# A change to a kernel

A Trainium2 kernel in raw Bass. Each change is traced through the code before it is run; then its result is given, and at the end why.

## The inputs

From the reference program:

~~~python
D_MODEL = 1024
BATCH = 1
SEQ = 256
DEPTH = 2
N_EVEN = (DEPTH + 1) // 2
N_ODD = DEPTH // 2
MLSTM_HEADS = 4
MLSTM_HEAD_DIM = 128
MLSTM_W = MLSTM_HEADS * MLSTM_HEAD_DIM
MLSTM_CHUNK = 128
CONV_K = 4
NSA_HEADS = 8
NSA_GROUPS = 2
NSA_HPG = NSA_HEADS // NSA_GROUPS
NSA_HEAD_DIM = 64
NSA_W = NSA_HEADS * NSA_HEAD_DIM
NSA_KV_W = NSA_GROUPS * NSA_HEAD_DIM
CMP_LEN = 32
CMP_STRIDE = 16
CMP_HIDDEN = 128
SEL_BLOCK = 64
SEL_TOPK = 16
WINDOW = 512
Q_BLOCK = 128
ROPE_THETA = 500000.0
ROPE_DIM = NSA_HEAD_DIM // 4
EVEN_MIX_W = MLSTM_W + NSA_W
MLSTM_SPLITS = (MLSTM_W,) * 5 + (MLSTM_HEADS, MLSTM_HEADS)
NSA_SPLITS = (NSA_W,) + (NSA_KV_W,) * 6 + (3 * NSA_HEADS, NSA_W)
MLSTM_COLS = sum(MLSTM_SPLITS)
NSA_COLS = sum(NSA_SPLITS)
EVEN_IN_COLS = MLSTM_COLS + NSA_COLS
HGRN_HEADS = 8
HGRN_HEAD_DIM = 128
HGRN_W = HGRN_HEADS * HGRN_HEAD_DIM
HGRN_CHUNK = 64
ODD_IN_COLS = 4 * HGRN_W
EPS = 1e-6
NEG = -1e30
DEPTH_2 = 1
N_META = 16
BLOCK = 128
HEAD_DIM = 64
D_FF = 2816
def setup_inputs(seed=0):
    out = dict(first_inputs(seed))
    for name, value in second_inputs(seed + 1).items():
        if name != "x":
            out[name + "_2"] = value
    return out
def setup_inputs(seed=0):
    import zlib
    import numpy as np
    out = dict(_drawn_inputs(seed))
    spreads = {}
    factors = {'mlstm_conv_b': 8.0,
     'mlstm_head_norm': 8.0,
     'nsa_q_norm': 8.0,
     'nsa_k_norm': 8.0,
     'cmp_k_pos': 8.0,
     'cmp_v_pos': 3.322,
     'hgrn_head_norm': 4.989,
     'ffn1_norm_2': 7.26,
     'mix_norm_2': 4.452,
     'rwkv_w_up_2': 4.806,
     'rwkv_k_k_2': 200.0,
     'rwkv_k_a_2': 3.846,
     'rwkv_lnx_w_2': 195.586,
     'rwkv_lnx_b_2': 194.794,
     'ffn2_norm_2': 27.916,
     'final_norm_2': 22.902}
    for name, (base, spread) in spreads.items():
        noise = np.random.default_rng([zlib.crc32(name.encode()), seed]).standard_normal(out[name].shape)
        drawn = base * np.exp(spread * noise) if base else spread * noise
        out[name] = __import__('jax').numpy.asarray(drawn.astype(out[name].dtype))
    for name, factor in factors.items():
        out[name] = (out[name] * factor).astype(out[name].dtype)
    return out
~~~

## The kernel

This version passes the check below. Parts that the changes do not touch are left out, as marked.

~~~python
from contextlib import ExitStack
import numpy as np
import concourse.bass as bass
from concourse import mybir
F32 = mybir.dt.float32
F32R = mybir.dt.float32r
BF16 = mybir.dt.bfloat16
U32 = mybir.dt.uint32
ALU = mybir.AluOpType
ACT = mybir.ActivationFunctionType
AX = mybir.AxisListType
P = 128
D = 1024
KT = D // P
T = 256
TM = 16
TT = T + TM
# ... lines 18 to 23 left out
SLOTS = 4
# ... lines 25 to 32 left out
H_UNITS = 32
# ... lines 34 to 38 left out
U_C = U_E + C_AFTER
U_EO = U_E + E_UNITS + C_UNITS
U_H = U_EO + KT
U_HO = U_H + H_UNITS
U_F1 = U_HO + KT
U_P = U_F1 + GU_UNITS + DN_UNITS
U_PO = U_P + P_UNITS
# ... lines 46 to 51 left out
ATT_AT = {j: p for p, j in enumerate((18, 19, 20, 21, 22, 23, 25, 27, 28))}
CMP_AT = {19: 0, 21: 1}
ML_AT = {j: m for m, j in enumerate(range(29, 34))}
EO_HALVES = ((4, 5, 6, 7), (0, 1, 2, 3))
PO_HALVES = ((0, 1, 2, 3), (4, 5, 6, 7))
# ... lines 57 to 63 stand in the diff
V_LOWS = tuple(V_LOW_AT.values())
P_RWKV = [12, 13, 4, 5, 6, 7, 0, 1, 2, 3] + [None] * 12 + [8, 9, 10, 11]
P_STICK = [None] * 10 + [(n, j) for j in range(4) for n in "qkv"] + [None] * 4
P_OWNER = "".join("a" if t is None else "v" for t in P_RWKV)
P_Z = {12: 0, 15: 1, 18: 2, 21: 3}
P_VT = {13: 0, 16: 1, 19: 2, 22: 3}
G_E = 0
G_EO = G_E + E_UNITS
G_H = G_EO + KT
G_HO = G_H + H_UNITS
G_F1 = G_HO + KT
G_P = G_F1 + GU_UNITS + KT
# ... lines 76 to 79 left out
MM_BANKS = 4
def chunk_bank(c):
    return (2, 3, 6, 7)[c]
def drained(owner, g):
    return OWNER[:g + 1].count(owner)
# ... lines 85 to 87 left out
    at, out = 0, {}
# ... lines 89 to 106 left out
def constants():
# ... lines 108 to 119 left out
    def rope(pos):
        half = 8
# ... lines 122 to 181 left out
    at = [0]
# ... lines 183 to 206 left out
    for half in EO_HALVES:
# ... lines 208 to 227 left out
    for half in PO_HALVES:
# ... lines 229 to 274 left out
    x_t = f["x"][0].T.reshape(KT, P, T).transpose(1, 0, 2)
    meta_t = f["meta_tokens_2"].T.reshape(KT, P, TM).transpose(1, 0, 2)
    x_in = np.concatenate([meta_t, x_t], 2)
    return {"stream": stream, "vec": vec, "row": row, "mat": mat, "cst": constants(),
            "x": np.ascontiguousarray(x_in, np.float32)}
# ... lines 280 to 289 stand in the diff
        "kk_raw", "kk_n2", "cum", "cum_x", "bonus_in", "g_in", "bonus_out"),
}
def groups_at(b):
    return (0, 1, 2) if b < TM else (0, 1)
def level_count(li, g):
# ... lines 295 to 297 left out
NORMS = ("norm0", "norm1", "ffn1", "mix", "ffn2", "final")
LATE = ("ffn1", "ffn2")
TINY = 2e-38
SUMMED = {"norm0": 7, "norm1": 5, "ffn1": 7, "mix": 5, "ffn2": 7, "final": 5}
def sums_up_to(tag):
    return sum(SUMMED[n] - 1 for n in NORMS[:NORMS.index(tag) + 1])
def used_by(g):
    if G_E <= g < G_E + E_UNITS:
        return even_unit(g - G_E) + 1
    for g0, u0 in ((G_EO, U_EO), (G_PO, U_PO)):
        if g0 <= g < g0 + KT:
            return u0 + 4 + (g - g0) // 2 + 1
    for g0, u0, n in ((G_H, U_H, H_UNITS), (G_HO, U_HO, KT),
                      (G_F1, U_F1, GU_UNITS), (G_P, U_P, P_UNITS), (G_F2, U_F2, GU_UNITS)):
        if g0 <= g < g0 + n:
            return u0 + (g - g0) + 1
    g0, u0 = (G_F1, U_F1) if g < G_P else (G_F2, U_F2)
    m = g - g0 - GU_UNITS
    return u0 + GU_UNITS + (FT * (m + 1) - 1) // KT + 1
def program(nc, stream, vec_d, row_d, mat_d, cst_d, x_d, out_d):
    with ExitStack() as ctx:
# ... lines 319 to 321 left out
        def S(name):
            for engine, names in ONCE.items():
                if name in names:
                    name = engine + "_once"
            if name not in sems:
                sems[name] = ctx.enter_context(nc.semaphore(name))
            return sems[name]
        def once(name):
            for names in ONCE.values():
                if name in names:
                    return S(name), names.index(name) + 1
# ... lines 333 to 335 left out
        aH = sb("aH", [P, KT, TT], F32R)
        aL = sb("aL", [P, KT, TT], F32R)
# ... lines 338 to 341 left out
        mixT = sb("mixT", [P, KT, TT], at=own)
        own.close()
        fxH = sb("fxH", [P, KT, TT], F32R)
        fxL = sb("fxL", [P, KT, TT], F32R)
# ... lines 346 to 349 left out
        eps = sb("eps", [P, 6])
# ... lines 351 to 355 left out
        ps = ctx.enter_context(nc.psum_tensor("ps", [P, 8, 512], F32))
# ... lines 357 to 405 left out
        fQ = sb("fQ", [P, 8, T], at=hg)
        fZ = mixT[:, :, TM:TT]
# ... lines 408 to 410 left out
        dif = sb("dif", [P, 2, 8 * T], at=hg)
# ... lines 412 to 459 left out
        tailV = tail[:, 256:320]
        mx.close()
        def late_tile(m):
            return ps[:, 4 + m % 2, 0:T]
# ... lines 464 to 470 stand in the diff
            at = CST[name]
            return cst[0:rows, at:at + n] if at < CST1 else cst1[0:rows, at - CST1:at - CST1 + n]
        def mid(ap, n):
            return ap.unsqueeze(1).broadcast_to([ap.shape[0], n, ap.shape[-1]])
        def end(ap, n):
            return ap.unsqueeze(2).broadcast_to([ap.shape[0], ap.shape[1], n])
        def in_order(eng, own):
            n = {}
            def step(ins, sem=own):
                key = next((e for e, names in ONCE.items() if sem in names), sem)
                n[key] = n.get(key, 0) + 1
                assert key == sem or once(sem)[1] == n[key], sem
                ins.then_inc(S(sem), 1)
                eng.wait_ge(S(sem), n[key])
# ... lines 485 to 487 left out
        def _(sp):
# ... lines 489 to 506 left out
            for k in range(0, KT, 2):
                sp.wait_ge(S("norm_h"), (len(NORMS) - 1) * KT + k + 2)
# ... lines 509 to 511 left out
        def _(pool):
            def low(s, u):
                pool.wait_ge(S("w_high"), u + 1)
                nc.gpsimd.tensor_tensor(wlo[:, s, :], ring[:, s, :], whi[:, s, :].bitcast(F32),
                                        ALU.subtract).then_inc(S("w_split"), 1)
# ... lines 517 to 526 left out
            def decays(lev):
# ... lines 528 to 535 left out
                nc.gpsimd.tensor_tensor(d[:, :, :, b:], cv[:, :, :, b:], ends, ALU.subtract).then_inc(S("lev_d"), 1)
# ... lines 537 to 554 left out
            for j in range(20, H_UNITS):
                if j in DECAYS_AT:
                    decays(DECAYS_AT[j])
                if j in V_LOWS:
                    pool.wait_ge(S("w_split"), U_H + j)
# ... lines 560 to 569 left out
        def _(pe):
            def mm(out, lhsT, rhs, start=True, stop=True):
                return nc.tensor.matmul(out, lhsT, rhs, start=start, stop=stop, skip_group_check=True)
            def mm3(out, l_high, l_low, r_high, r_low, start, stop):
                mm(out, l_high, r_high, start, False)
                mm(out, l_high, r_low, False, False)
                return mm(out, l_low, r_high, False, stop)
            def weights(u):
                pe.wait_ge(S("w_split"), u + 1)
                return [w[:, u % SLOTS, :].rearrange("p (k n) -> p k n", n=P) for w in (whi, wlo)]
            def bank(g):
                if g >= MM_BANKS:
# ... lines 582 to 592 stand in the diff
                xh, xl = acts(tag)
                parts = [weights(u + j) + [bank(g + j)] for j in range(2)]
                for k in range(KT):
                    pe.wait_ge(S(ready[0]), ready[1] + k + 1)
                    for wh, wl, b in parts:
                        m = mm3(ps[:, b, 0:TT - t0], wh[:, k, :], wl[:, k, :], xh[:, k, t0:TT], xl[:, k, t0:TT],
                                k == 0, k == KT - 1)
                        if k == KT - 1:
                            m.then_inc(S("w_used"), 1)
            def token_pair(u, g, ready):
# ... lines 603 to 605 left out
                wh, wl = [w[:, u % SLOTS:u % SLOTS + 2, :] for w in (whi, wlo)]
                for tt in range(2):
                    for k in range(KT):
                        pe.wait_ge(S(ready[0]), ready[1] + k + 1)
# ... lines 610 to 612 left out
                m.then_inc(S("w_used"), 2)
# ... lines 614 to 630 left out
            def even_in():
                ready = ("norm_h", 0)
# ... lines 633 to 677 left out
            def doubled():
                pe.wait_ge(S("drained_a"), drained("a", G_E + E_KC + 1))
# ... lines 680 to 683 left out
            def compress():
                pe.wait_ge(S("xc_ready"), 10)
                for kind in range(2):
                    for half in range(2):
                        wh, wl = weights(U_C + 2 * kind + half)
# ... lines 689 to 692 left out
                        m.then_inc(S("w_used"), 1)
            def small_columns():
                pe.wait_ge(S("consts_in"), 64)
                pe.wait_ge(S("drained_a"), drained("a", G_E + E_SMALL))
# ... lines 697 to 718 left out
            def forget_sums():
# ... lines 720 to 722 left out
                mm(ps[:, 4, 4:8], C("ones"), gl[:, 3, 0:4], False, True).then_inc(S("bcum"), 1)
# ... lines 724 to 745 left out
            def mlstm_back(h):
                pe.wait_ge(S("mlstm_st"), h + 1)
                if h == 0:
                    pe.wait_ge(S("att_o"), 8)
                    pe.wait_ge(S("drained_v"), drained("v", G_E + E_V + 3))
# ... lines 751 to 758 left out
            def head_squares():
                pe.wait_ge(*once("mh_sq"))
                for h in range(4):
                    m = mm(ps[:, 4 + h, 0:T], C("ones"), rs[:, h, :])
                m.then_inc(S("mh_ss"), 1)
            def compressed_scores():
# ... lines 765 to 771 left out
                m.then_inc(S("cmp_s"), 1)
# ... lines 773 to 812 left out
            def outputs(p):
# ... lines 814 to 820 left out
                for turn in range(qt + 1):
                    t = p if p < 4 else 4 + 2 * (p - 4) + turn
                    pe.wait_ge(S("att_pt"), t + 1)
                    for n, (kind, st, g) in enumerate(blocks(p, turn)):
                        m = mm(ps[64 * g:64 * g + 64, 7, 0:P], vsw[:, kind, st, 64 * g:64 * g + 64], pt[:, t % 2, n * P:(n + 1) * P],
# ... lines 826 to 834 stand in the diff
                        wh, wl = weights(U_EO + 4 * h + m)
                        b = bank(G_EO + m) if h == 0 else (G_EO + m) % MM_BANKS
                        for i in range(2):
                            for n, k in enumerate(half):
                                pe.wait_ge(S("mix_split"), 4 * h + n + 1)
                                last = mm3(ps[:, b, i * T:(i + 1) * T], wh[:, 4 * i + n, :], wl[:, 4 * i + n, :],
                                           fxH[:, k, TM:TT], fxL[:, k, TM:TT], h == 0 and i == 0 and n == 0, h == 1 and n == 3)
                            if h == 0 and m == 1 and i == 0:
                                head_squares()
                        last.then_inc(S("w_used"), 1)
# ... lines 845 to 851 stand in the diff
                        feature_tile(U_H + j, G_H + j, TM, ready)
                    if j in LEVEL_AT:
                        level(LEVEL_AT[j])
            def level(lev):
                q = qkl[:, lev % 2, :].rearrange("p (h t w) -> p h t w", h=8, t=2)
                pe.wait_ge(S("lev_qk"), lev + 1)
                if lev < 8:
                    for j in range(16):
                        h, tt = j // 2, j % 2
                        key = q[:, h, tt, :] if lev else fK[:, h, tt * P:(tt + 1) * P]
                        query = q[:, h, tt, :] if lev else fQ[:, h, tt * P:(tt + 1) * P]
                        if lev and j % 4 == 0:
                            pe.wait_ge(S("lev_a"), 4 * (lev - 1) + j // 4 + 1)
                        m = mm(ps[:, 4 + j // 4, (j % 4) * P:(j % 4 + 1) * P], key, query)
                        if j % 4 == 3:
                            m.then_inc(S("lev_s"), 1)
                else:
                    for h in range(8):
                        if h % 4 == 0:
                            pe.wait_ge(S("lev_a"), 4 * 7 + h // 4 + 1)
                        m = mm(ps[:, 4 + h // 4, (h % 4) * P:(h % 4 + 1) * P], q[:, h, 0, :], q[:, h, 1, :])
# ... lines 873 to 896 stand in the diff
                def gate_up(it, f4):
                    for j in range(2 * f4, 2 * f4 + 2):
                        pe.wait_ge(S("w_split"), it * 8 + (u0 + j + 1))
                        pe.wait_ge(S("drained_v"), it * 8 + (d0 + j - 3))
                        s = (u0 + j) % SLOTS
                        for k in range(KT):
                            at = slice(k * P, (k + 1) * P)
                            m = mm3(ps[:, (g0 + j) % MM_BANKS, 0:TT - c0], whi[:, s, at], wlo[:, s, at], xh[:, k, c0:TT], xl[:, k, c0:TT],
                                    k == 0, k == KT - 1)
                        m.then_inc(S("w_used"), 1)
                if tag == "ffn1":
                    pe.wait_ge(S("meta_lo"), KT)
                feature_pair(u0, g0, c0, ("norm_h", NORMS.index(tag) * KT), tag)
                norm(tag, TT - c0)
# ... lines 911 to 917 left out
                for m in range(KT):
                    b = bank(g0 + GU_UNITS + m)
                    for k in range(FT):
                        n = m * FT + k
                        u = u0 + GU_UNITS + n // KT
                        if n % KT == 0:
                            wh, wl = weights(u)
                        if m == 0:
                            pe.wait_ge(S("drained_v"), d0 + 2 * k + 2)
                        last = mm3(ps[:, b, 0:TT - c0], wh[:, n % KT, :], wl[:, n % KT, :], fH[:, k, c0:TT], fL[:, k, c0:TT],
                                   k == 0, k == FT - 1)
                        if n % KT == KT - 1:
                            last.then_inc(S("w_used"), 1)
            def mixed(h, m):
                wh, wl = weights(U_PO + 4 * h + m)
                b = (G_PO + m) % MM_BANKS
                for i in range(2):
                    for n, k in enumerate(PO_HALVES[h]):
                        pe.wait_ge(S("mix_split"), 2 * KT + 4 * h + n + 1)
                        last = mm3(ps[:, b, i * T:(i + 1) * T], wh[:, 4 * i + n, :], wl[:, 4 * i + n, :],
                                   aH[:, k, TM:TT], aL[:, k, TM:TT], h == 0 and i == 0 and n == 0, h == 1 and n == 3)
                last.then_inc(S("w_used"), 1)
# ... lines 940 to 943 left out
                    feature_tile(U_P + j, G_P + j, 0, ("norm_h", 3 * KT))
# ... lines 945 to 954 left out
            def decay_rates():
# ... lines 956 to 958 left out
                m.then_inc(S("lora_w"), 1)
            def learning_rates():
# ... lines 961 to 963 left out
                m.then_inc(S("lora_a"), 1)
            def key_lengths():
# ... lines 966 to 969 left out
                m.then_inc(S("kk_ss"), 1)
            def stick_logits(m):
                pe.wait_ge(S("drained_a"), drained("a", G_P + 11 + 3 * m))
# ... lines 973 to 981 left out
                for lo, hi in ((0, 128), (272, 400), (416, 432)):
                    for e in range(2):
                        last = mm(ps[:, 4 + e, lo:hi], ident_bf[:], notyet_bf[:, 0:hi - lo], False, False)
                last.then_inc(S("sb_z"), 1)
            def stick_values(j, g):
                pe.wait_ge(S("drained_a"), drained("a", g))
# ... lines 988 to 992 left out
            def stick_sums(m):
                pe.wait_ge(S("sb_sp"), m + 1)
                for e in range(2):
# ... lines 996 to 1001 left out
                    last = mm(z[:, 416:432], C("nge"), s[:, 416:432], False, True)
                last.then_inc(S("sb_rest"), 1)
            def stick_outputs(m):
# ... lines 1005 to 1008 left out
                for lo, a0, a1, k in ((0, 0, 272, 0), (128, 272, 416, 1), (256, 416, 432, 2)):
                    for e in range(2):
                        at = (2 * m + e) * 64
                        last = mm(ps[64 * e:64 * e + 64, 7, lo:272], sbvt[:, k, at:at + 64], zA[:, e, a0:a1], k == 0, k == 2)
                last.then_inc(S("sb_av"), 1)
            def rwkv():
# ... lines 1015 to 1036 left out
                pe.wait_ge(S("drained_v"), drained("v", G_P + P_UNITS - 1))
# ... lines 1038 to 1122 left out
                for c in range(4):
# ... lines 1124 to 1128 left out
                    for j in whole:
                        for a in range(2):
                            hh, h = slice((2 * j + a) * 64, (2 * j + a) * 64 + 64), 8 * p + 2 * j + a
                            k0, k1 = [tokb[halves[e], w, p * 512:(p + 1) * 512][:, hh] for w in range(2)]
# ... lines 1133 to 1190 left out
                m.then_inc(S("bonus"), 1)
# ... lines 1192 to 1198 left out
                m.then_inc(S("g_out"), 1)
# ... lines 1200 to 1221 left out
        def _(act):
            step, act_n = in_order(act, "act_step")
            def func(out, in_, f, sem="act_step", **kw):
                step(nc.scalar.activation(out, in_, f, **kw), sem)
            LOG_EXP = "natural_log_exp_and_others"
            EXP_TANH = "exp_and_others"
            def square(tag, k, c0, n):
                if tag in LATE:
                    act.wait_ge(S("resid_x"), LATE.index(tag) * KT + k + 1)
                    func(acts(tag)[0][:, k, TM:TT], late_tile(k), ACT.Identity, "norm_hi", scale=V(tag, k))
                elif tag != "norm0":
                    act.wait_ge(S(before_norm[tag][0]), before_norm[tag][1] + k + 1)
                func(sq_sum(tag, n) if k == 0 and tag != "norm0" else sq[:, k, 0:n], xT[:, k, c0:c0 + n], ACT.Square, "norm_sq")
            def meta_high():
                for k in range(KT):
                    func(acts("ffn1")[0][:, k, 0:TM], xT[:, k, 0:TM], ACT.Identity, "meta_hi", scale=V("ffn1", k))
            def norm(tag, n):
                act.wait_ge(S("norm_ss"), NORMS.index(tag) + 1)
                func(rstd[:, 0:n], ps[:, 7, 0:n], ACT.Ln, scale=1.0 / D, bias=eps[:, 0:1])
                func(rstd[:, 0:n], rstd[:, 0:n], ACT.Exp, "norm_rstd", scale=-0.5)
                if tag == "norm0":
                    high(1)
                if tag in ("norm0", "norm1", "mix"):
# ... lines 1245 to 1254 stand in the diff
                    act.wait_ge(S(f"x_in{k // 2}"), 16)
                    square("norm0", k, TM, T)
                high(0)
                act.wait_ge(S("setup"), 6)
# ... lines 1259 to 1263 left out
            def squares_behind(tag, u0, n_units, g0, c0, n):
                nc.scalar.preload_act_table_set(LOG_EXP)
                k = 0
                for u in range(u0, u0 + n_units):
                    while k < KT and used_by(g0 + k) <= u + 1:
                        square(tag, k, c0, n)
# ... lines 1270 to 1277 left out
            def ahead(u, it=0):
                if u + SLOTS >= N_UNITS:
                    return
                v = u + SLOTS
                act.wait_ge(S("w_used"), it * 8 + (u + 1))
                high(v, it)
            def high(v, it=0):
                act.wait_ge(S(f"w_ready{v % SLOTS}"), it * (8 // SLOTS * 16) + 16 * (v // SLOTS + 1))
                nc.scalar.activation(whi[:, v % SLOTS, :], ring[:, v % SLOTS, :], ACT.Copy).then_inc(S("w_high"), 1)
# ... lines 1287 to 1289 left out
            before_norm = {"norm1": ("drained_v", drained("v", G_EO - 1)), "ffn1": ("drained_v", drained("v", G_HO - 1)),
                           "mix": ("drained_v", drained("v", G_F1 + GU_UNITS - 1)), "ffn2": ("drained_v", drained("v", G_PO - 1)),
                           "final": ("drained_v", drained("v", G_F2 + GU_UNITS - 1))}
            def drain(g, out, width=T, bias=None, rows=P):
                act.wait_ge(S("w_used"), used_by(g))
                kw = {"bias": bias} if bias is not None else {}
                func(out, ps[0:rows, g % MM_BANKS, 0:width], ACT.Identity, "drained_a", **kw)
            def even_in():
# ... lines 1298 to 1306 left out
                for j in range(E_UNITS):
                    if E_QK <= j < E_QK + 8:
                        convolved(j)
                    elif E_OWNER[j] == "a":
                        drain(G_E + j, dst[j], bias=V("ev_b", j))
# ... lines 1312 to 1315 left out
                    last = ATT_AT.get(j) == 8
# ... lines 1317 to 1328 left out
                    if j == 25:
                        act.wait_ge(S("drained_v"), drained("v", G_E + E_QK + 7))
# ... lines 1331 to 1341 left out
            def memory_out():
# ... lines 1343 to 1346 left out
                act.wait_ge(*once("mh_ss"))
# ... lines 1348 to 1351 left out
                for h in range(4):
                    act.wait_ge(S("mix_x"), h + 5)
                    func(fxH[:, h, TM:TT], ps[:, 4 + h, 0:T], ACT.Copy, "mix_hi")
            def convolved(j):
                g, m = G_E + j, j - E_QK
                now = ps[:, g % MM_BANKS, 0:T]
                act.wait_ge(S("w_used"), used_by(g))
# ... lines 1359 to 1405 left out
            def mlstm(m):
# ... lines 1407 to 1411 left out
                if m < 4:
# ... lines 1413 to 1417 left out
                    func(mE[:, m % 2, T:T + P], ps[:, 5, T:T + P], ACT.Exp, "mlstm_e", scale=-1.0,
                         bias=gl[:, 5, 4 + m:5 + m])
            def weighted(p, turn):
# ... lines 1421 to 1424 left out
                func(pt[:, t % 2, :], ps[:, 6, :], ACT.Copy, "att_pt")
            def attend(p):
                if p >= 1:
                    for turn in range(1 if p <= 4 else 2):
                        weighted(p, turn)
                if p < 8:
                    nk = P * (p // 4 + 1)
                    act.wait_ge(S("att_max"), p + 1)
                    for g in range(2):
                        for kind in range(2):
                            func(prob[:, p % 2, g, kind * T:kind * T + nk], ps[:, 4 + g, kind * T:kind * T + nk], ACT.Exp, "att_exp",
                                 bias=pst[:, p % 2, 0, 2 * g + kind:2 * g + kind + 1],
# ... lines 1437 to 1443 stand in the diff
                    ahead(U_H + j)
                    act.wait_ge(S("w_used"), used_by(G_H + j))
                    if j < H_Q:
                        func(now, now, ACT.Tanh, "f_th", scale=0.5, bias=V("fp_b", j))
                    elif j < H_Z0:
                        if j >= 11:
                            gate_tanh(j - H_Q)
                    elif j == H_Z0 or j >= H_Z1:
                        m = 0 if j == H_Z0 else j - H_Z1 + 1
                        func(now, now, ACT.Identity, bias=V("z_b", m))
                        func(fZ[:, m, :], now, ACT.Tanh, "z_th", scale=0.5)
# ... lines 1455 to 1458 left out
            def logarithms(part):
                gates, keys = [ps[:, 4 + 2 * i:6 + 2 * i, :].rearrange("p a b -> p (a b)") for i in range(2)]
                half = lambda t, i: t[:, 4 * i:4 * i + 4, :].rearrange("p a b -> p (a b)")
                if part == 0:
                    nc.scalar.preload_act_table_set(LOG_EXP)
                    act.wait_ge(S("drained_v"), drained("v", G_H + 7))
# ... lines 1465 to 1479 left out
            def powers(levels):
                for lev in [n + 1 for n in levels]:
                    b = (LEVELS + (P,))[lev - 1]
                    d, o = [t.rearrange("p (n w) -> p n w", w=2 * b) for t in (dif[:, (lev - 1) % 2, :], qkl[:, lev % 2, :])]
# ... lines 1484 to 1489 left out
                    else:
                        cv = fC.rearrange("p (n w) -> p n w", w=2 * b)
                        act.wait_ge(S("lev_qk"), lev - 1)
                        for n in range(8):
                            func(o[:, n, 0:b], fLK[:, n, 0:b], ACT.Exp, "lev_e" if n == 7 else "act_step", bias=cv[:, n, b - 1:b])
                        func(d[:, :, b:], cv[:, :, b:], ACT.Exp, "lev_e")
# ... lines 1496 to 1511 stand in the diff
                    ahead(u0 + 2 * f4, it)
                    act.wait_ge(S("ffn_gate"), it * 4 + (first + f4 + 1))
                    act.wait_ge(S("drained_v"), it * 8 + (d0 + 2 * f4 + 1 - 8))
                    nc.scalar.activation(fth[:, f4, c0:TT], ps[:, (g0 + 2 * f4) % MM_BANKS, 0:TT - c0], ACT.Tanh,
                                         scale=0.5).then_inc(S("ffn_th"), 1)
                    ahead(u0 + 2 * f4 + 1, it)
# ... lines 1518 to 1523 left out
            def mixer_in():
                def lora():
                    act.wait_ge(S("drained_v"), drained("v", G_P + 1))
                    func(pr[0:32, 12, 1:1 + TT], pr[0:32, 12, 1:1 + TT], ACT.Tanh, "lora_th")
                    func(pr[:, 13, 1:1 + TT], pr[:, 13, 1:1 + TT], ACT.Tanh, "g_th", scale=0.5)
                def decay_rates():
                    act.wait_ge(*once("lora_w"))
                    for j in range(4):
                        func(pD[:, j, :], ps[:, 4 + j, 0:TT], ACT.Tanh, "decay_th" if j == 3 else "act_step", scale=0.5, bias=V("w0", j))
                def learning_rates():
                    act.wait_ge(*once("lora_a"))
# ... lines 1535 to 1556 left out
                for j in range(P_UNITS):
                    act.wait_ge(S("w_used"), used_by(G_P + j))
                    now = ps[:, (G_P + j) % MM_BANKS, 0:TT]
                    if P_RWKV[j] is None:
                        kind, m = P_STICK[j]
                        func(stick[kind][:, m, 0:TT], now, ACT.Copy, "drained_a", scale=0.125 if kind == "q" else 1.0)
                    else:
                        if n_shift == 0:
                            act.wait_ge(S("sb_pad"), 3)
                        if n_shift >= 4:
                            before = [g for g in range(j) if P_RWKV[g] is not None][n_shift - 4]
                            act.wait_ge(S("drained_v"), drained("v", G_P + before))
# ... lines 1569 to 1656 left out
        def _(dve):
            step, dve_n = in_order(dve, "dve_step")
            def tt(out, a, b, op, sem="dve_step"):
                step(nc.vector.tensor_tensor(out, a, b, op), sem)
            def ts(out, a, s1, s2, op0, op1=None, sem="dve_step"):
                if op1 is None:
                    step(nc.vector.tensor_scalar(out, a, s1, s2, op0), sem)
                else:
                    step(nc.vector.tensor_scalar(out, a, s1, s2, op0, op1), sem)
            def stt(out, a, s, b, op0, op1, sem="dve_step"):
                step(nc.vector.scalar_tensor_tensor(out=out, in0=a, scalar=s, in1=b, op0=op0, op1=op1), sem)
# ... lines 1668 to 1674 left out
            def norm(tag, c0, n, w):
# ... lines 1676 to 1686 left out
                for j in range(KT + lag):
                    if j < KT:
                        nc.vector.scalar_tensor_tensor(out=hT[:, j, c0:c0 + n], in0=xT[:, j, c0:c0 + n], scalar=V(w, j),
                                                       in1=rstd[:, 0:n], op0=ALU.mult, op1=ALU.mult)\
                            .then_inc(S("norm_x" if split else "norm_h"), 1)
# ... lines 1692 to 1695 left out
                    if split and j >= lag:
                        k = j - lag
                        dve.wait_ge(S("norm_hi"), i + k + 1)
                        nc.vector.tensor_tensor(aL[:, k, c0:c0 + n], hT[:, k, c0:c0 + n], aH[:, k, c0:c0 + n].bitcast(F32),
                                                ALU.subtract).then_inc(S("norm_h"), 1)
                dve.wait_ge(S("norm_h"), i + KT)
                dve_n["norm_h"] = i + KT
                dve_n["norm_h"] = i + KT
            def mix_low(n, k, c0):
                dve.wait_ge(S("mix_hi"), n)
                tt(aL[:, k, c0:TT], mixT[:, k, c0:TT], aH[:, k, c0:TT].bitcast(F32), ALU.subtract, "mix_split")
            def mix_split(k, c0):
# ... lines 1708 to 1718 left out
            def scaled_vectors():
                tt(lbs[:, 0, :], vec[:, VEC["lb0"]:VEC["lb0"] + 8], vec[:, VEC["lb1"]:VEC["lb1"] + 8], ALU.subtract, "lb_arg")
                for name, n, f in (("w0", 8, 0.5), ("mnorm", 4, 0.25), ("hnorm", 8, 0.5), ("nqk", 4, 0.125), ("fp_b", 8, 0.5)):
                    ts(vec[:, VEC[name]:VEC[name] + n], vec[:, VEC[name]:VEC[name] + n], f, None, ALU.mult, sem="setup")
                ts(vec[:, VEC["nmu"]:VEC["nmu"] + 14], vec[:, VEC["mu"]:VEC["mu"] + 14], -1.0, 1.0, ALU.mult, ALU.add, sem="setup")
            def drain_pair(g, outs, off):
                dve.wait_ge(S("w_used"), used_by(g + 1))
                for j, out in enumerate(outs):
                    src = ps[:, (g + 1) % MM_BANKS, :].rearrange("p (t u n) -> p t u n", t=2, u=2)[:, :, j, :]
                    tt(out, src, mid(row[:, off + j * P:off + (j + 1) * P], 2), ALU.add, "drained_v")
            def convolved(j):
                g, m = G_E + j, j - E_QK
                dve.wait_ge(S("conv_start"), m + 1)
                for tap in range(3):
                    lag = 3 - tap
                    stt(qk[:, m, lag:T], ps[:, g % MM_BANKS, 0:T - lag], V("conv_w", 4 * m + tap), qk[:, m, lag:T], ALU.mult, ALU.add,
                        "drained_v" if tap == 2 else "dve_step")
            def even_in():
                between = {4: (small_columns,), 5: (forget,), 6: (gate_columns,), 8: (gate_maxima, compress), 10: (normalized, hidden),
                           11: (rotated,), 14: (kc_n,), 15: (kc_rot,), 16: (gated,), 18: (compressed,)}
                for j in range(E_UNITS):
# ... lines 1740 to 1756 left out
                    if j == 32:
                        for n in range(4):
                            at = mixT[:, 4 + n, TM:TT]
                            dve.wait_ge(S("mix_hi"), n + 1)
                            tt(fxL[:, 4 + n, TM:TT], at, fxH[:, 4 + n, TM:TT].bitcast(F32), ALU.subtract, "mix_split")
                dve.sem_inc(S("mix_x"), 4)
# ... lines 1763 to 1765 left out
                dve.wait_ge(*once("mh_sq"))
                stt(hm[:], th[:, 0:4, :], 1.0, hm[:], ALU.add, ALU.mult)
                tt(hm[:], hm[:], oz[:, 4:8, :], ALU.mult)
                dve.wait_ge(*once("mh_rs"))
                now = lambda h: ps[:, 4 + h, 0:T]
                for h in range(5):
                    if h < 4:
                        stt(now(h), hm[:, h, :], V("mnorm", h), now(h), ALU.mult, ALU.mult, "mix_x")
                    if h >= 1:
                        dve.wait_ge(S("mix_hi"), h + 4)
# ... lines 1776 to 1850 left out
            def compressed():
                dve.wait_ge(*once("cmp_s"))
# ... lines 1853 to 1891 left out
            def residual(tag, g0, c0, scale=1.0):
                wide = TT if tag in ("ffn1", "mix") else T
                for m in range(KT + 1):
                    if m < KT:
                        dve.wait_ge(S("w_used"), used_by(g0 + m))
# ... lines 1897 to 1900 left out
                        if tag in LATE:
                            stt(late_tile(m), out, scale, xT[:, m, c0:TT], ALU.mult, ALU.add, "drained_v")
                            step(nc.vector.tensor_copy(xT[:, m, c0:TT], late_tile(m)), "resid_x")
                        else:
                            stt(xT[:, m, c0:TT], out, scale, xT[:, m, c0:TT], ALU.mult, ALU.add, "drained_v")
# ... lines 1906 to 1914 left out
                stt(low, late_tile(k), V(tag, k), high.bitcast(F32), ALU.mult, ALU.subtract, "norm_h")
# ... lines 1916 to 1920 left out
            def hgrn_in():
                for j in range(8):
# ... lines 1923 to 1928 left out
                    ts(fK[:, j, :], now, 1.0, lbs[:, 3, j:j + 1], ALU.subtract, ALU.mult, "f_ready")
                    ts(fF[:, j, :], now, lbs[:, 1, j:j + 1], lbs[:, 2, j:j + 1], ALU.mult, ALU.add, "drained_v")
                for m in range(9):
                    if m < 8:
                        now = ps[:, (G_H + H_Q + m) % MM_BANKS, 0:T]
                        dve.wait_ge(S("w_used"), used_by(G_H + H_Q + m))
                        ts(now, now, V("qp_b", m), None, ALU.add, sem="q_biased")
# ... lines 1936 to 1939 left out
                    if m >= 1:
                        twice_gated(G_H + H_Q + m - 1, fQ[:, m - 1, :], "q_th", m - 1)
                dve.sem_inc(S("lev_qk"), 1)
                dve_n["lev_qk"] = 1
                for j in range(H_Z0, H_UNITS):
# ... lines 1945 to 1951 stand in the diff
                        products(LEVEL_AT[j] + 1)
                        banks_of(LEVEL_AT[j])
                    if j in V_LOW_AT:
                        low_of_unit(V_LOW_AT[j])
            def sums_of_logarithms(i):
# ... lines 1957 to 1959 left out
                step(nc.vector.tensor_tensor_scan(sums, dif[:, 0, 0:4 * T], gates, 0.0, ALU.mult, ALU.add), "f_scan")
                dve.wait_ge(S("k_log"), i + 1)
                tt(fLK[:, 4 * i:4 * i + 4, :], keys.rearrange("p (a b) -> p a b", a=4), sums.rearrange("p (a b) -> p a b", a=4),
                   ALU.subtract, "key_log")
            def low_of_unit(j):
                u = U_H + j
                dve.wait_ge(S("w_high"), u + 1)
                tt(wlo[:, u % SLOTS, :], ring[:, u % SLOTS, :], whi[:, u % SLOTS, :].bitcast(F32), ALU.subtract, "w_split_v")
            def twice_gated(g, out, ready, m):
                dve.wait_ge(S(ready), m + 1)
                stt(out, out, 1.0, ps[:, g % MM_BANKS, 0:T], ALU.add, ALU.mult, "drained_v")
            def banks_of(lev):
                for j in range(4):
# ... lines 1973 to 1975 left out
                    if lev == 0:
                        v = lambda ap: ap.rearrange("p (n w) -> p n w", n=4)
                        tt(v(out), v(src), mid(C("ident"), 4), ALU.mult, "lev_a")
                    else:
# ... lines 1980 to 1982 left out
                        step(nc.vector.copy_predicated(v(out, 4), m.bitcast(U32), v(src, 4)), "lev_a")
            def products(lev):
                b = (LEVELS + (P,))[lev - 1]
                view = lambda ap: ap.rearrange("p (n w) -> p n w", w=2 * b)
                d, o = view(dif[:, (lev - 1) % 2, :]), view(qkl[:, lev % 2, :])
                flat = lambda t: view(t[:].rearrange("p a b -> p (a b)"))
                dve.wait_ge(S("lev_e"), 2 * lev)
                tt(o[:, :, b:], d[:, :, b:], flat(fQ)[:, :, b:], ALU.mult, "lev_qk")
            def hgrn():
# ... lines 1992 to 2009 stand in the diff
                    half, prod = fhalf[:, c0:TT], ps[:, (g0 + 2 * f4 + 1) % MM_BANKS, 0:TT - c0]
                    gate = ps[:, (g0 + 2 * f4) % MM_BANKS, 0:TT - c0]
                    dve.wait_ge(S("w_used"), it * 8 + (u0 + 2 * f4 + 1))
                    nc.vector.tensor_tensor(gate, gate, rstd[:, 0:TT - c0], ALU.mult).then_inc(S("ffn_gate"), 1)
                    dve.wait_ge(S("ffn_th"), it * 4 + (first + f4 + 1))
                    dve.wait_ge(S("drained_v"), it * 8 + (d0 + 2 * f4))
                    nc.vector.scalar_tensor_tensor(out=half, in0=fth[:, f4, c0:TT], scalar=1.0,
                                                   in1=gate, op0=ALU.add,
                                                   op1=ALU.mult).then_inc(S("drained_v"), 1)
                    dve.wait_ge(S("drained_v"), it * 8 + (d0 + 2 * f4 + 1))
                    dve.wait_ge(S("w_used"), it * 8 + (u0 + 2 * f4 + 2))
                    nc.vector.tensor_tensor(prod, half, prod, ALU.mult).then_inc(S("ffn_act"), 1)
                    dve.wait_ge(S("ffn_act"), it * 4 + (first + f4 + 1))
                    nc.vector.tensor_copy(fH[:, f, c0:TT], prod).then_inc(S("ffn_hi"), 1)
                    dve.wait_ge(S("ffn_hi"), it * 4 + (first + f4 + 1))
                    nc.vector.tensor_tensor(fL[:, f, c0:TT], prod, fH[:, f, c0:TT].bitcast(F32),
                                            ALU.subtract).then_inc(S("drained_v"), 1)
                    dve.wait_ge(S("drained_v"), it * 8 + (d0 + 2 * f4 + 2))
# ... lines 2028 to 2032 left out
                dve.wait_ge(S("drained_v"), d0 + GU_UNITS)
                dve_n["drained_v"] += GU_UNITS
                residual("mix" if first == 0 else "final", g0 + GU_UNITS, c0, 0.25)
            def mixer_in():
                k = pr[:, 4:8, 1:1 + TT]
                flat = lambda t: t[:].rearrange("p a b -> p (a b)")
                def raw_keys():
                    for j in range(4):
                        ts(pK[:, j, :], k[:, j, :], V("k_k", j), None, ALU.mult, sem="kk_raw" if j == 3 else "dve_step")
# ... lines 2042 to 2047 left out
                def key_lengths():
                    dve.wait_ge(*once("kk_ss"))
                    ts(pT[:], ps[:, 4:8, 0:TT], 1e-24, None, ALU.max, sem="kk_n2")
# ... lines 2051 to 2086 left out
                for j in range(P_UNITS):
                    i = P_RWKV[j]
                    if i is not None:
                        dve.wait_ge(S("shift"), n_shift + 1)
                        stt(pr[:, i, 1:1 + TT], ps[:, (G_P + j) % MM_BANKS, 0:TT], V("nmu", i), pS[:, n_shift % 4, 0:TT],
                            ALU.mult, ALU.add, "drained_v")
# ... lines 2093 to 2101 left out
            def rwkv():
# ... lines 2103 to 2115 left out
                second = C("rlev", 6 * 64)[:, 0:64].bitcast(U32)
# ... lines 2117 to 2170 left out
                dve.wait_ge(*once("bonus"))
# ... lines 2172 to 2176 left out
                dve.wait_ge(*once("g_out"))
# ... lines 2178 to 2215 left out
~~~

## The check

Each version is built for the chip and then run in the instruction-level simulator with its race detector on. The run must end, and the outputs must be finite and agree with the reference within bounds. A version can fail by a data race, a semaphore race, a deadlock, NaN or inf, wrong values, a read of memory that it has not written, or a refusal by the build. The simulator fills memory that was never written with NaN and refuses most reads of bytes that still belong to an earlier tile. The race detector takes semaphore waits and drains, with what follows from them, as order. Queue order serves between TensorE's matmuls and transposes, except in the row-tile case below; on another engine it does not order a compute instruction's write after an earlier compute instruction's read, whatever the distance. It also counts as data races, when nothing orders them, two engines on one PSUM bank and 32-partition quadrant, reads included; two matmuls from different row tiles of one tiling mode into one bank and quadrant; and two Pool instructions in which different Q7 cores both read or both write the same 16 partitions, the cores being counted from each operand's start partition. A wait on an engine's compute instruction covers its earlier compute instructions. Most reads of SBUF or PSUM bytes last written under another tensor's name are refused, padding included.

## Change 1, to the kernel above

~~~diff
--- before.py
+++ after.py
@@ -57,7 +57,7 @@
 H_F, H_Q, H_Z0, H_IV, H_Z1 = 0, 8, 16, 17, 25
 H_OWNER = "v" * 32
 H_PAIRS = (17, 19, 21, 23)
-LEVEL_AT = {18: 0, 20: 1, 22: 2, 24: 3, 26: 4, 27: 5, 29: 6, 30: 7, 31: 8}
+LEVEL_AT = {18: 0, 20: 1, 22: 2, 24: 3, 26: 4, 27: 5, 29: 6, 30: 7}
 POWERS_AT = {16: 0, 18: 1, 20: 2, 22: 3, 24: 4, 26: 5, 27: 6, 29: 7}
 DECAYS_AT = {20: 1, 21: 2, 23: 3, 25: 4, 27: 5, 28: 6, 30: 7}
 V_LOW_AT = {}
@@ -280,10 +280,10 @@
 ONCE = {
     "TensorE": (
         "small_t", "bcum", "gate_rows", "dup_done", "nqk_ss", "nqk_rot", "hx_t", "w2_done", "kc_ss", "kc_rot",
-        "cmp_s", "mh_ss", "hg_o", "hg_o2", "hg_ss", "hg_ss2", "lora_w", "lora_a", "kk_ss", "bonus", "g_out"),
+        "cmp_s", "mh_ss", "hg_ss", "hg_ss2", "lora_w", "lora_a", "kk_ss", "bonus", "g_out"),
     "ScalarE": (
         "lb_e", "log1p", "nqk_sq", "hx_sq", "hx_th", "hx_f", "kc_sq", "kc_rs", "gates_th", "nz_th", "cmp_e", "qk_th",
-        "mh_sq", "mh_rs", "hg_sq", "hg_sq2", "hg_rs", "hg_rs2",
+        "mh_sq", "mh_rs", "hg_rs", "hg_rs2",
         "lora_th", "g_th", "decay_th", "a_th", "kk_sq", "kk_rs", "e_c", "e_cx", "e_nc", ),
     "VectorE": (
         "lb_arg", "logf", "hx_arg", "gelu_ready", "kc_n", "kc_ready", "cmp_sub", "cmp_p",
@@ -464,7 +464,7 @@
         def sq_sum(tag, n):
             return ps[:, 6 if tag in LATE else 5, 0:n]
         def acts(tag):
-            return (fxH[:], fxL[:]) if tag in ("ffn1", "ffn2") else (aH[:], aL[:])
+            return (fxH[:], fxL[:]) if tag in ("second", "ffn2") else (aH[:], aL[:])
         def V(name, i=0):
             return vec[:, VEC[name] + i:VEC[name] + i + 1]
         def C(name, n=P, rows=P):
@@ -582,11 +582,12 @@
                     who = OWNER[g - MM_BANKS]
                     pe.wait_ge(S("drained_" + who), drained(who, g - MM_BANKS))
                 return g % MM_BANKS
-            def feature_tile(u, g, t0, ready):
+            def feature_tile(u, g, t0, ready, tag=None):
                 (wh, wl), b = weights(u), bank(g)
+                xh, xl = acts(tag)
                 for k in range(KT):
                     pe.wait_ge(S(ready[0]), ready[1] + k + 1)
-                    m = mm3(ps[:, b, 0:TT - t0], wh[:, k, :], wl[:, k, :], aH[:, k, t0:TT], aL[:, k, t0:TT],
+                    m = mm3(ps[:, b, 0:TT - t0], wh[:, k, :], wl[:, k, :], xh[:, k, t0:TT], xl[:, k, t0:TT],
                             k == 0, k == KT - 1)
                 m.then_inc(S("w_used"), 1)
             def feature_pair(u, g, t0, ready, tag=None):
@@ -826,9 +827,9 @@
                                False, turn == qt and n >= 2)
                 m.then_inc(S("att_av"), 1)
             def project(u0, g0, nth, t0):
-                feature_pair(u0, g0, t0, ("mix_split", nth * KT))
+                feature_pair(u0, g0, t0, ("mix_split", nth * KT), "second")
                 for m in range(2, KT):
-                    feature_tile(u0 + m, g0 + m, t0, ("mix_split", nth * KT))
+                    feature_tile(u0 + m, g0 + m, t0, ("mix_split", nth * KT), "second")
             def project_halves():
                 for h, half in enumerate(EO_HALVES):
                     for m in range(4):
@@ -845,7 +846,7 @@
             def hgrn_in():
                 ready = ("norm_h", KT)
                 feature_pair(U_H, G_H, TM, ready)
-                for j in range(2, H_UNITS):
+                for j in range(2, H_UNITS - 1):
                     if j in H_PAIRS:
                         token_pair(U_H + j, G_H + j, ready)
                     elif j - 1 not in H_PAIRS:
@@ -873,24 +874,25 @@
                         if h % 4 == 3:
                             m.then_inc(S("lev_s"), 1)
             def hgrn():
-                pe.wait_ge(S("lev_a"), 4 * 8 + 2)
+                level(8)
                 for h in range(8):
+                    if h in (0, 2):
+                        pe.wait_ge(S("lev_a"), 4 * 8 + h // 2 + 1)
                     o = ps[:, 4 + h // 2, (h % 2) * T:(h % 2 + 1) * T]
                     v0, v1 = [ivt[:, tt, h * P:(h + 1) * P] for tt in range(2)]
                     mm(o[:, 0:P], v0, hA[:, h, 0, :])
                     mm(o[:, P:T], v0, hX[:, h, :], True, False)
                     m = mm(o[:, P:T], v1, hA[:, h, 1, :], False, True)
-                    if h == 3:
+                    if h % 2:
                         m.then_inc(S("hg_o"), 1)
-                m.then_inc(S("hg_o2"), 1)
-                pe.wait_ge(S("drained_v"), drained("v", G_HO - 1))
                 for j in range(4):
-                    if j % 2 == 0:
-                        pe.wait_ge(*once(("hg_sq", "hg_sq2")[j // 2]))
-                    m = mm(ps[:, j, :], C("ones"), dif[:, 0, j * 512:(j + 1) * 512])
+                    pe.wait_ge(S("hg_sq"), j + 1)
+                    pe.wait_ge(S("hg_pz"), 2 * j + 2)
+                    m = mm(ps[:, 4 + j, :], C("ones"), dif[:, 0, j * 512:(j + 1) * 512])
                     if j == 1:
                         m.then_inc(S("hg_ss"), 1)
                 m.then_inc(S("hg_ss2"), 1)
+                feature_tile(U_H + H_UNITS - 1, G_H + H_UNITS - 1, TM, ("norm_h", KT))
             def ffn(tag, u0, g0, first, c0):
                 d0 = drained("v", g0 - 1)
                 xh, xl = acts(tag)
@@ -1245,10 +1247,10 @@
                     for k in range(KT):
                         act.wait_ge(S("norm_x"), ("norm0", "norm1", "mix").index(tag) * KT + k + 1)
                         func(aH[:, k, TT - n:TT], hT[:, k, TT - n:TT], ACT.Copy, "norm_hi")
-            def mix_high(ready, seen, tiles, c0):
+            def mix_high(ready, seen, tiles, c0, tag=None):
                 for i, k in enumerate(tiles):
                     act.wait_ge(S(ready), seen + i + 1)
-                    func(aH[:, k, c0:TT], mixT[:, k, c0:TT], ACT.Copy, "mix_hi")
+                    func(acts(tag)[0][:, k, c0:TT], mixT[:, k, c0:TT], ACT.Copy, "mix_hi")
             def norm0():
                 nc.scalar.preload_act_table_set(LOG_EXP)
                 for k in range(KT):
@@ -1437,7 +1439,7 @@
                                  accum_out=pst[:, p % 2, 1, 2 * g + kind:2 * g + kind + 1])
             def hgrn_in():
                 nc.scalar.preload_act_table_set(EXP_TANH)
-                for j in range(H_UNITS):
+                for j in range(H_UNITS - 1):
                     now = ps[:, (G_H + j) % MM_BANKS, 0:T]
                     if j == 11:
                         logarithms(3)
@@ -1496,16 +1498,23 @@
             def hgrn():
                 nc.scalar.preload_act_table_set(LOG_EXP)
                 meta_high()
-                for i in range(2):
-                    act.wait_ge(*once(("hg_o", "hg_o2")[i]))
-                    func(dif[:, 0, i * 1024:(i + 1) * 1024], ps[:, 4 + 2 * i:6 + 2 * i, :].rearrange("p a b -> p (a b)"), ACT.Square,
-                         ("hg_sq", "hg_sq2")[i])
+                for j in range(4):
+                    act.wait_ge(S("hg_o"), j + 1)
+                    func(dif[:, 0, j * 512:(j + 1) * 512], ps[:, 4 + j, :], ACT.Square, "hg_sq")
+                second = lambda k0, k1: mix_high("mix_x", KT + k0, range(k0, k1), TM, "second")
                 for i in range(2):
                     act.wait_ge(*once(("hg_ss", "hg_ss2")[i]))
-                    r = dif[:, 1, i * 1024:(i + 1) * 1024]
-                    func(r, ps[:, 2 * i:2 * i + 2, :].rearrange("p a b -> p (a b)"), ACT.Ln, scale=1.0 / P, bias=eps[:, 0:1])
+                    r = ps[:, 4 + 2 * i:6 + 2 * i, :].rearrange("p a b -> p (a b)")
+                    func(r, r, ACT.Ln, scale=1.0 / P, bias=eps[:, 0:1])
                     func(r, r, ACT.Exp, ("hg_rs", "hg_rs2")[i], scale=-0.5)
-                mix_high("mix_x", KT, range(KT), TM)
+                    second(2 * i, 2 * i + 2)
+                second(4, 5)
+                nc.scalar.preload_act_table_set(EXP_TANH)
+                second(5, 6)
+                act.wait_ge(S("z_biased"), 1)
+                func(fZ[:, 7, :], ps[:, (G_HO - 1) % MM_BANKS, 0:T], ACT.Tanh, "z_th", scale=0.5)
+                second(6, 8)
+                ahead(U_HO - 1)
             def ffn(u0, g0, first, c0):
                 d0 = drained("v", g0 - 1)
                 def gate(it, f4):
@@ -1945,7 +1954,7 @@
                     if j in H_PAIRS:
                         m = j - H_IV
                         drain_pair(G_H + j, [ivt[:, :, (m + i) * P:(m + i + 1) * P] for i in range(2)], ROW["iv"] + m * P)
-                    elif j - 1 not in H_PAIRS and j < H_UNITS - 1:
+                    elif j - 1 not in H_PAIRS and j < H_UNITS - 2:
                         m = 0 if j == H_Z0 else j - H_Z1 + 1
                         twice_gated(G_H + j, fZ[:, m, :], "z_th", m)
                     if j in LEVEL_AT and LEVEL_AT[j] < 8:
@@ -1992,18 +2001,45 @@
                 for j in range(2):
                     dve.wait_ge(S("lev_s"), 4 * 8 + j + 1)
                     step(nc.vector.tensor_copy(hX[:, 4 * j:4 * j + 4, :], ps[:, 4 + j, :].rearrange("p (h w) -> p h w", h=4)), "lev_a")
-                twice_gated(G_H + H_UNITS - 1, fZ[:, 7, :], "z_th", 7)
+                twice_gated(G_H + H_UNITS - 2, fZ[:, 6, :], "z_th", 6)
+                head = lambda h: ps[:, 4 + h // 2, (h % 2) * T:(h % 2 + 1) * T]
+                weighted = fQ[:, 7, :]
+                for h in range(KT):
+                    if h % 2 == 0:
+                        dve.wait_ge(S("hg_sq"), h // 2 + 1)
+                    if h < 7:
+                        stt(fZ[:, h, :], head(h), V("hnorm", h), fZ[:, h, :], ALU.mult, ALU.mult, "hg_pz")
+                    else:
+                        ts(weighted, head(h), V("hnorm", h), None, ALU.mult, sem="hg_pz")
                 meta_low()
-                for h in range(KT + 1):
-                    at = slice(h * T, (h + 1) * T)
-                    if h in (0, 4):
-                        dve.wait_ge(*once(("hg_rs", "hg_rs2")[h // 4]))
-                        half = slice(h * T, (h + 4) * T)
-                        tt(dif[:, 1, half], dif[:, 1, half], ps[:, 4 + h // 2:6 + h // 2, :].rearrange("p a b -> p (a b)"), ALU.mult)
-                    if h < KT:
-                        stt(mixT[:, h, TM:TT], dif[:, 1, at], V("hnorm", h), fZ[:, h, :], ALU.mult, ALU.mult, "mix_x")
-                    if h >= 1:
-                        mix_low(KT + h, h - 1, TM)
+                def scaled(h):
+                    tt(fZ[:, h, :], fZ[:, h, :], head(h), ALU.mult, "mix_x")
+                def low_part(h):
+                    dve.wait_ge(S("mix_hi"), KT + h + 1)
+                    tt(fxL[:, h, TM:TT], mixT[:, h, TM:TT], fxH[:, h, TM:TT].bitcast(F32), ALU.subtract, "mix_split")
+                dve.wait_ge(*once("hg_rs"))
+                scaled(0)
+                scaled(1)
+                low_part(0)
+                scaled(2)
+                low_part(1)
+                scaled(3)
+                last = ps[:, (G_HO - 1) % MM_BANKS, 0:T]
+                dve.wait_ge(S("w_used"), used_by(G_HO - 1))
+                ts(last, last, V("z_b", 7), None, ALU.add, sem="z_biased")
+                dve.wait_ge(*once("hg_rs2"))
+                scaled(4)
+                low_part(2)
+                scaled(5)
+                low_part(3)
+                low_part(4)
+                scaled(6)
+                tt(weighted, weighted, head(7), ALU.mult)
+                low_part(5)
+                twice_gated(G_HO - 1, fZ[:, 7, :], "z_th", 7)
+                tt(fZ[:, 7, :], fZ[:, 7, :], weighted, ALU.mult, "mix_x")
+                low_part(6)
+                low_part(7)
             def ffn(u0, g0, first, c0):
                 d0 = drained("v", g0 - 1)
                 def pair(it, f4, f):
~~~

### Trace

1. Hunks in order.
 - `LEVEL_AT` loses `31: 8`.
 - `ONCE` drops `hg_o`, `hg_o2`, `hg_sq`, `hg_sq2`.
 - `acts`: "second" and "ffn2" take fxH/fxL; "ffn1" moves to aH/aL.
 - `feature_tile` and `project` gain a tag.
 - PE `hgrn_in` stops at unit 30.
 - PE `hgrn` runs `level(8)`, heads in banks 4-7, sums of squares into banks 4-7 instead of 0-3, then unit 31.
 - `mix_high` gains a tag.
 - ACT `hgrn_in` stops at 30; ACT `hgrn` squares per bank, takes Ln/Exp in place in PSUM, copies into fxH, does the tanh of z tile 7 and `ahead(U_HO - 1)`.
 - DVE drains tile 30 in `hgrn`, multiplies heads into fZ (`hg_pz`), puts head 7 in fQ[:, 7], adds the bias of tile 31 (`z_biased`), and writes low parts to fxL.

2. Semaphore names. `once("hg_ss")`, `once("hg_ss2")`, `once("hg_rs")` and `once("hg_rs2")` remain in their lists, in issue order. The removed names are now used only through `S(...)`, so `hg_o`, `hg_sq`, `hg_pz` and `z_biased` are separate counters, each raised by one engine. In `step`, `key == sem` for them, so the assertion holds. No printed `once("hg_o")` or `once("hg_sq")` survives.

3. Does `level(8)` still run once, with its inputs? PE finishes the j=30 tile and `level(7)`, then calls it in `hgrn`. It waits `lev_qk` 9, supplied by `products(8)` at DVE j=30 from `LEVEL_AT[30] + 1`. Head 0 waits `lev_a` 29 (bank 4 of level 7 read), head 4 waits 30 (bank 5). DVE never used key 31, because of `LEVEL_AT[j] < 8`. ACT's last `POWERS_AT` key is 29, inside its shortened loop.

4. Head outputs. The hX copies raise `lev_a` to 33 (bank 4) and 34 (bank 5). At h=0 PE waits 4*8+0+1 = 33, so bank 4 is read and hX[:, 0:4] is present; at h=2 it waits 34, before bank 5 is written and before hX[:, 4:8] is read at h=4. Banks 6 and 7 were read by 32. While PE writes bank 4, DVE may copy bank 5: different banks. The early start at 33 is sound.

5. Reuse of banks 4-7. h=1,3,5,7 raise `hg_o` to 1..4. ACT waits j+1 and squares bank 4+j into dif[:, 0, 512j:512j+512]. DVE waits `hg_sq` h//2+1 at even h, so it reads bank 4+j only after ACT has left it. Per bank, `hg_pz` gains two. PE before sum j waits `hg_sq` j+1 and `hg_pz` 2j+2:
 - j=0: 1 and 2.
 - j=2: 3 and 6.
 - j=3: 4 and 8.

 Both readers are finished before `ps[:, 4 + j, :]` is overwritten, with start true. The PSUM page counts reads by two engines on one bank as collisions; these waits separate them. Old dif[:, 0] users precede, through `lev_a` and PE's `hg_o`.

6. In-place rsqrt. `hg_ss` is raised at j=1 and covers j=0; ACT works on banks 4-5 while PE writes 6-7. `hg_ss2` covers those. DVE's `scaled(0..3)` follow `hg_rs`, `scaled(4..6)` and head 7 follow `hg_rs2`. Column layout agrees: bank 4+h//2, half h%2, in square, sum and `head(h)`. ScalarE may write fp32 PSUM. Each DVE instruction has one PSUM tensor input, as the Trainium skill's PSUM page demands.

7. fQ[:, 7] as scratch: is anyone still reading fQ? `products(8)` is the last printed DVE reader and `step` waits for its completion; the PE read at level 0 precedes its `lev_s`. `ts` writes it with `hg_pz`, then `tt` reads it under the same name. Value: o·hnorm·rstd, later times (tanh+1)·z. Same product as before.

8. Tile 31. PE issues it after the sums; `bank` waits drained group 27, done in the DVE loop. It raises `w_used` to U_HO, which DVE awaits as `used_by(G_HO - 1)`. DVE biases the bank in place; ACT waits `z_biased` 1, writes fZ[:, 7], `z_th` 8; `twice_gated` with m=7 waits 8. Tile 30: `z_th` 7 comes from ACT's j=30 (m=6), and m=6 waits 7. Drains stay in order 30, 31. The next user of tile 31's bank is G_HO+3, whose `bank` waits that drain. The removed PE wait on `drained("v", G_HO - 1)` protected banks 0-3, which the sums no longer touch.

9. Can the three engines cross-wait? By hand: DVE scaled 0,1 → `mix_x` 10; ACT second(0,2) → `mix_hi` 10; low 0, scaled 2, low 1, scaled 3 → `mix_x` 12. DVE waits unit 31: PE needs only all `hg_sq`/`hg_pz`, already given, plus weights whose high part came from `ahead(U_H + 27)`. ACT meanwhile reaches `hg_rs2`, then second(2,4) with 11 and 12. DVE scaled 4 → 13, low 2, scaled 5 → 14, low 3, low 4 (`mix_hi` 13 from second(4,5)), scaled 6 → 15, low 5 needs 14 from second(5,6), which needs only `mix_x` 14. The tanh needs `z_biased`, already raised. Then `mix_x` 16, second(6,8), low 6, low 7. The waits finish. `ahead(U_HO - 1)` comes last and only feeds U_HO+3, not needed by the first HO pair.

10. Buffer swap. `meta_high` now writes aH[:, k, 0:TM] while PE may still read aH for unit 31. That read is `t0 = TM`, columns 16:272; bytes are disjoint. `square("ffn1")` writes aH[:, k, TM:TT] after `resid_x`, which follows DVE's wait on `w_used` for an HO group, later on PE than unit 31. The norm "mix" overwrites aH only after the ffn1 residual. Under the names fxH/fxL the last reads were by the EO matmuls, long counted in `w_used`. PE's ffn1 takes `acts(tag)`, consistent with the writers. The bodies of `meta_low` and of the late low split are left out; whether they name `acts` cannot be seen.

11. Activation tables. Ln and Exp run under LOG_EXP; EXP_TANH is preloaded before the Tanh, and only Copy follows in `hgrn`. `squares_behind` preloads LOG_EXP again. Nothing loose here.

12. Weighing. No ordering gap or wrong count follows from the printed lines. The riskiest new access is the sum matmul over head banks, closed by `pe.wait_ge(S("hg_pz"), 2 * j + 2)` together with the `hg_sq` wait. The remaining doubt is the unseen low-part code for ffn1. Forecast: a pass.

Verdict before the run: it passes the check (chance of passing: 84 in 100).

### Result

The version passed the check. It also gave the right result on a Trainium2 chip.

## Why change 1 passed

A near version failed with a data race:

~~~text
PsumBankConflict: PSUM bank conflict (core 0): Activation READ(ps) and the earlier DVE READ(ps) both use PSUM bank 4, partitions 0-31, and nothing orders them: the earlier instruction is DVE instruction #328 and engine Activation is only synchronized with DVE instructions through #326.
[cut]
~~~

From that version to this one (the hunks that bear on the fault; one other is left out):

~~~diff
--- before.py
+++ after.py
@@ -884,11 +884,9 @@
                     mm(o[:, P:T], v0, hX[:, h, :], True, False)
                     m = mm(o[:, P:T], v1, hA[:, h, 1, :], False, True)
-                    if h == 3:
+                    if h % 2:
                         m.then_inc(S("hg_o"), 1)
-                m.then_inc(S("hg_o2"), 1)
                 for j in range(4):
-                    if j % 2 == 0:
-                        pe.wait_ge(*once(("hg_sq", "hg_sq2")[j // 2]))
-                        pe.wait_ge(S("hg_pz"), 2 * j + 4)
+                    pe.wait_ge(S("hg_sq"), j + 1)
+                    pe.wait_ge(S("hg_pz"), 2 * j + 2)
                     m = mm(ps[:, 4 + j, :], C("ones"), dif[:, 0, j * 512:(j + 1) * 512])
                     if j == 1:
@@ -1501,8 +1499,7 @@
                 nc.scalar.preload_act_table_set(LOG_EXP)
                 meta_high()
-                for i in range(2):
-                    act.wait_ge(*once(("hg_o", "hg_o2")[i]))
-                    func(dif[:, 0, i * 1024:(i + 1) * 1024], ps[:, 4 + 2 * i:6 + 2 * i, :].rearrange("p a b -> p (a b)"), ACT.Square,
-                         ("hg_sq", "hg_sq2")[i])
+                for j in range(4):
+                    act.wait_ge(S("hg_o"), j + 1)
+                    func(dif[:, 0, j * 512:(j + 1) * 512], ps[:, 4 + j, :], ACT.Square, "hg_sq")
                 second = lambda k0, k1: mix_high("mix_x", KT + k0, range(k0, k1), TM, "second")
                 for i in range(2):
@@ -2009,6 +2006,6 @@
                 weighted = fQ[:, 7, :]
                 for h in range(KT):
-                    if h % 4 == 0:
-                        dve.wait_ge(*once(("hg_o", "hg_o2")[h // 4]))
+                    if h % 2 == 0:
+                        dve.wait_ge(S("hg_sq"), h // 2 + 1)
                     if h < 7:
                         stt(fZ[:, h, :], head(h), V("hnorm", h), fZ[:, h, :], ALU.mult, ALU.mult, "hg_pz")
~~~

The place most easily broken is where the Square and the hnorm multiply read the same head banks. ACT reads bank 4+j after `act.wait_ge(S("hg_o"), j + 1)`; DVE reads it as `head(h)` for h = 2j and 2j+1. Two reads by different engines on one bank and quadrant already conflict: the check says "reads included", and the Trainium skill's PSUM page says that colliding reads raise an error on silicon.

What keeps it right is `dve.wait_ge(S("hg_sq"), h // 2 + 1)` at even h. `hg_sq` is raised by the Square on bank 4+j, so DVE enters a bank only after ACT has left it.

The near version let DVE wait on `hg_o`/`hg_o2`, the same PE signals that released ACT. Nothing then ordered the two readers. The message names an Activation read and an earlier DVE read of bank 4, with ACT synchronized to DVE only through #326. DVE #328 is likely an early `hg_pz` multiply and the ACT read likely the first Square; the message does not map the numbers.

PE's overwrite of the bank is held by `hg_sq` j+1 and `hg_pz` 2j+2, which makes both readers finish first.

The trace in hindsight. Step 5 decided it: "so it reads bank 4+j only after ACT has left it" is exactly the order that the near version lacked. Recounted: `hg_o` 1 to 4, `hg_sq` 1 to 4, `hg_pz` 2, 4, 6, 8 hold, as do step 9's `mix_x` 10 to 16 and step 8's `z_th` 8. Step 12 named the PE overwrite as the riskiest access, whereas the near run failed earlier, between the two readers.

Step 10 left open whether `meta_low` and the late low split follow the changed `acts`; their lines are left out, and the pass shows that the version as built gives right values. The chip result is reported separately and was right too.

To carry over. When one of two engines' reads of a PSUM bank is moved to run beside the other, check that one reader waits on the other's completion and not merely on the matmul that filled the bank.
